# A change to a kernel

A Trainium2 kernel in Tile. Each change is traced through the code before it is run; then its result is given, and at the end why.

## The inputs

From the reference program:

~~~python
D_MODEL = 1024
BATCH = 1
SEQ = 512
DEPTH = 2
DEC_BATCH = 8
DEC_SEQ = 16
PAST_LEN = 512
CHUNK = 64
N_META = 16
Q_BLOCK = 128
EPS = 1e-6
N_AB = (DEPTH + 1) // 2
N_CD = DEPTH // 2
MIX_WIDTH = D_MODEL
S5_WIDTH = D_MODEL // 2
S5_GROUP = 16
G_A = S5_WIDTH // S5_GROUP
P_A = 64
DH_B = 64
H_B = D_MODEL // 256
DV_B = 2 * DH_B
DIFF_QK = H_B * 2 * DH_B
DIFF_V = H_B * DV_B
DH_C = 64
H_C = D_MODEL // 128
FOX_W = H_C * DH_C
FOX_BIAS = 3.0
H_D = D_MODEL // 128
NOPE_D = 64
ROPE_D = 32
V_D = 64
Q_LORA = 3 * D_MODEL // 8
KV_LORA = D_MODEL // 4
ROPE_THETA = 10000.0
D_FF = 256 * ((8 * D_MODEL // 3 + 255) // 256)
AB_IN = S5_WIDTH + 2 * DIFF_QK + DIFF_V
AB_SPLITS = (S5_WIDTH, S5_WIDTH + DIFF_QK, S5_WIDTH + 2 * DIFF_QK)
CD_IN = 3 * FOX_W + H_C + Q_LORA + KV_LORA + ROPE_D
CD_SPLITS = (FOX_W, 2 * FOX_W, 3 * FOX_W, 3 * FOX_W + H_C, 3 * FOX_W + H_C + Q_LORA, 3 * FOX_W + H_C + Q_LORA + KV_LORA)
kernel_name = 'hybrid_streaming_encoder_step'
~~~

The reference program's inputs, by name, type and shape:

~~~text
x_prompt: float32 [1, 512, 1024]
x_sample: float32 [8, 16, 1024]
state_s5_re: float32 [1, 8, 32, 64]
state_s5_im: float32 [1, 8, 32, 64]
cache_diff_k: float32 [1, 8, 512, 4, 128]
cache_diff_v: float32 [1, 8, 512, 4, 128]
cache_fox_k: float32 [1, 8, 512, 8, 64]
cache_fox_v: float32 [1, 8, 512, 8, 64]
cache_fox_logf: float32 [1, 8, 512, 8]
cache_mla_ckv: float32 [1, 8, 512, 256]
cache_mla_kpe: float32 [1, 8, 512, 32]
meta_tokens: float32 [16, 1024]
ffn_norm: float32 [2, 2, 1024]
ffn_w_in: float32 [2, 2, 1024, 5632]
ffn_w_out: float32 [2, 2, 2816, 1024]
mix_norm: float32 [2, 1024]
ab_w_in: float32 [1, 1024, 2048]
ab_w_out: float32 [1, 1024, 1024]
s5_a_re: float32 [1, 32, 64]
s5_a_im: float32 [1, 32, 64]
s5_log_step: float32 [1, 32]
s5_b_re: float32 [1, 32, 64, 16]
s5_b_im: float32 [1, 32, 64, 16]
s5_c_re: float32 [1, 32, 16, 64]
s5_c_im: float32 [1, 32, 16, 64]
s5_d: float32 [1, 512]
s5_glu_w: float32 [1, 512, 512]
s5_glu_b: float32 [1, 512]
diff_q_norm: float32 [1, 64]
diff_k_norm: float32 [1, 64]
diff_lam: float32 [1, 4, 64]
diff_sub_norm: float32 [1, 128]
cd_w_in: float32 [1, 1024, 2216]
cd_w_out: float32 [1, 1024, 1024]
fox_q_norm: float32 [1, 64]
fox_k_norm: float32 [1, 64]
fox_f_bias: float32 [1, 8]
mla_q_a_norm: float32 [1, 384]
mla_q_b: float32 [1, 384, 768]
mla_kv_a_norm: float32 [1, 256]
mla_kv_b: float32 [1, 256, 1024]
mla_q_norm: float32 [1, 96]
mla_k_norm: float32 [1, 96]
~~~

## The kernel

This version passes the check below. Parts that the changes do not touch are left out, as marked.

~~~python
import math
from contextlib import ExitStack
from itertools import chain, islice
import numpy as np
import concourse.bass as bass
import concourse.tile as tile
from concourse import mybir
F = mybir.dt.float32
R = mybir.dt.float32r
I32 = mybir.dt.int32
AF = mybir.ActivationFunctionType
OP = mybir.AluOpType
AX = mybir.AxisListType
PSUM = bass.MemoryType.PSUM
DRAM = bass.MemoryType.DRAM
T = 656
HB = 328
NM = 16
NP = 528
EPS = 1e-6
BIG = 1e30
TILES = [(0, 16)] + [(16 + 128 * i, 128) for i in range(5)]
NS = 173
MAGIC = 12582912.0
INV2PI = 1.0 / (2.0 * math.pi)
PI_C1 = 6.28125
PI_C2 = 0.0019350051879882812
# ... lines 28 to 34 stand in the diff
    for n, k in items:
        d[n] = (o, k)
        o += k
    d["_n"] = o
    return d
PC = _layout(("gain", 48), ("are", 16), ("aim", 16), ("ls", 16), ("d", 16), ("glub", 4), ("sub", 1),
             ("h0re", 128), ("h0im", 128), ("dq", 1), ("fq", 1), ("mq", 1), ("mk", 1))
RA = _layout(("dk", 64), ("lam", 256))
RD = _layout(("fk", 64), ("fb", 8), ("qa", 384), ("kva", 256))
C0 = _layout(("ident", 128), ("diag16", 16))
CA = _layout(("slot", 133), ("live", NS), ("msel", 1))
CB = _layout(("dbase", 528), ("dsamp", 528), ("dmeta", 16), ("cmb", 128))
CD = _layout(("tri", 128), ("tri16", 16), ("edge", 64), ("cos", 96), ("sin", 96), ("samp", 8))
SCAN = _layout(("ET", 256), ("C0", 128), ("C1", 128), ("D", 128), ("cos", NS), ("sin", NS))
def shape_constants():
    f = np.float32
    c = {n: np.zeros((128, l["_n"]), f) for n, l in (("c0", C0), ("ca", CA), ("cb", CB), ("cd", CD))}
    def put(name, a):
        for n, l in (("c0", C0), ("ca", CA), ("cb", CB), ("cd", CD)):
            if name in l:
                o, w = l[name]
                c[n][:a.shape[0], o:o + w] = a.reshape(a.shape[0], w)
    p = np.arange(128)
    put("ident", np.eye(128, dtype=f))
    k = np.arange(528)
    base = np.abs(p[:, None] + 400 - k[None]).astype(f)
    base[:64, 464:] = BIG
    put("dbase", base)
    hh, q16 = p // 32, p % 16
    sl = np.array(SLOPES, f)[hh]
    put("dsamp", sl[:, None] * np.abs(512 + q16[:, None] - k[None]).astype(f))
# ... lines 66 to 78 left out
    slot = np.concatenate([np.arange(133), np.tile(np.arange(5), 8)]).astype(f)
    put("slot", np.tile(slot[:133], (128, 1)))
    put("live", np.tile((slot > 0).astype(f), (128, 1)))
# ... lines 82 to 86 left out
def prepare(i):
# ... lines 88 to 106 left out
    o["cdqkv"] = np.stack([moving(cd[:, 512 * j:512 + 512 * j], 512).reshape(128, 4, 1024).transpose(1, 0, 2)
# ... lines 108 to 123 left out
    o["ckT"] = ck.reshape(8, 512, 2, 128).transpose(0, 3, 2, 1).reshape(8, 128, 1024)
# ... lines 125 to 135 left out
    st = lambda a: a.reshape(16, 2, 64).transpose(1, 2, 0).reshape(128, 16)
# ... lines 137 to 158 left out
    keys = {"dk": "diff_k_norm", "fk": "fox_k_norm", "fb": "fox_f_bias", "qa": "mla_q_a_norm", "kva": "mla_kv_a_norm",
            "lam": "diff_lam"}
    for nm, l in (("ra", RA), ("rd", RD)):
        o[nm] = np.concatenate([i[keys[n]][0].reshape(-1) for n in l if n != "_n"])[None]
# ... lines 163 to 168 left out
def weave(*streams):
    live = [[0.0, i, g, n] for i, (g, n) in enumerate(streams)]
    while live:
        e = min(live, key=lambda e: (e[0], e[1]))
        e[0] += 1.0 / e[3]
        if next(e[2], live) is live:
            live.remove(e)
        else:
            yield
def pipeline(items, n0, n1):
    last = None
    for first, second in items:
        yield from weave((first, n0), (last, n1)) if last else first
        last = second
    yield from last
def jobs(items, n1):
    last = None
    for first, n0, second in items:
        if last:
            next(last)
            yield from weave((first, n0), (last, n1))
        else:
            yield from first
        last = second
    yield from last
def stagger(items):
    items, live = iter(items), []
# ... lines 196 to 210 left out
def wait(n):
    for _ in range(n):
        yield
def run(g):
    for _ in g:
        pass
class Kern:
    def __init__(self, tc, io, dbg=None):
        self.tc, self.nc, self.io, self.dbg = tc, tc.nc, io, dbg
# ... lines 220 to 225 left out
    def pool(self, name, side, bufs=1):
        es = ExitStack()
        return es.enter_context(self.tc.tile_pool(name=name, bufs=bufs, side=side, reuse_waits="tile")), es.close
# ... lines 229 to 260 left out
    def rsqrt(self, y, v, shape):
        nc = self.nc
        t = self.sm.tile(shape, I32, name="rq_t")
        yi = self.sm.tile(shape, I32, name="rq_y")
        b = self.sm.tile(shape, F, name="rq_b")
# ... lines 266 to 272 left out
    def const(self, pool, lay, name, rows=False, queue=None):
        t = pool.tile([128, lay["_n"]], F, name="t_" + name)
        ap = self.io[name]
        (queue or self.nc.scalar).dma_start(t, ap.to_broadcast([128, lay["_n"]]) if rows else ap)
        return {n: t[:, v[0]:v[0] + v[1]] for n, v in lay.items() if n != "_n"}
    def raw(self, ap, n, pool=None):
        t = (pool or self.wp).tile([128, 1056], F, name="wraw", tag="wraw")
# ... lines 280 to 282 left out
        return [(pool or self.wp).tile([128, 1056], R, name=n, tag=n) for n in ("whi", "wlo")]
    def wload(self, ap, n, pool=None, tag="w"):
        return self.wload3(ap, n, pool, tag)[:2]
# ... lines 286 to 289 left out
        raw = pool.tile([128, 1056], F, name="wraw", tag="wraw")[:p, :n]
# ... lines 291 to 310 left out
    def spare(self, k):
        return self.tp.tile([128, T], F, name="sq", tag=("us", "gs")[k % 2])
# ... lines 313 to 321 left out
    def stats(self, rows=True):
# ... lines 323 to 331 left out
        v = self.sm.tile([128, 6], F, name="st_v")
# ... lines 333 to 336 left out
        if not rows:
# ... lines 338 to 403 left out
    def ffn(self, li, gi, last=False, beside=iter(()), w0=None, groups=(5, 5, 4, 4, 4), plain=2, ready=False, then=None):
# ... lines 405 to 429 left out
        def simple(f):
            ps = []
            for i in range(2):
                w = w0[i] if w0 and not f else self.wload(wi[li, f, :, 1024 * i:1024 * i + 1024], 1024)
# ... lines 434 to 484 left out
        def head(f, nxt):
# ... lines 486 to 499 left out
            if nxt:
# ... lines 501 to 512 left out
            if nxt:
# ... lines 514 to 528 left out
        def wout(f0, gs, f=None):
            n = len(gs)
            for o in range(8):
                w = self.wload(wo[li, :, o, f0 * 128:(f0 + n) * 128], n * 128)
# ... lines 533 to 560 left out
        run(beside)
# ... lines 562 to 587 left out
    def evacuated(self, ps, width):
        for t, (s, n) in enumerate(TILES):
            a = self.av.tile([128, 512], F, name="a", tag="a")
# ... lines 591 to 604 left out
    def project_qk(self, src, gain, out, put):
        nc = self.nc
        ps = []
        def finish():
            a = self.evacuate(ps, 512)
            yield
            st = self.sm.tile([128, 6, 8], F, name="qk_st", tag="qk_st", bufs=2)
            nc.vector.memset(st[:, 0], 1.0)
            groups = lambda x: x.rearrange("p (g d) -> p g d", d=64)
            for t in range(6):
                n, w = a[t].shape
                sq = self.ap.tile([128, 512], F, name="qk_sq", tag="sq", bufs=1)[:n, :w]
                nc.scalar.activation(sq, a[t], AF.Square)
                nc.vector.tensor_reduce(st[:n, t, 0:w // 64], groups(sq), op=OP.add, axis=AX.X)
            v = self.sm.tile([128, 48], F, name="qk_v", tag="qk_v", bufs=1)
            nc.vector.tensor_scalar(v, st.rearrange("p a b -> p (a b)"), 1.0 / 64, EPS, op0=OP.mult, op1=OP.add)
            r = self.sm.tile([128, 6, 8], F, name="qk_r", tag="qk_r", bufs=2)
            self.rsqrt(r.rearrange("p a b -> p (a b)"), v, [128, 48])
            for t in range(6):
                n, w = a[t].shape
                av, g = groups(a[t]), w // 64
                nc.vector.tensor_tensor(av, av, r[:n, t, 0:g, None].to_broadcast([n, g, 64]), op=OP.mult)
                if gain is not None:
                    nc.gpsimd.tensor_tensor(av, av, gain[:n, None, :].to_broadcast([n, g, 64]), op=OP.mult)
                    self.put_rows(out, t, a[t])
            for t, (s, n) in enumerate(TILES):
                yield
                b = self.btile()
                bv = b.rearrange("p (c k) -> p c k", c=4)
                if t:
                    for c in range(4):
                        nc.tensor.transpose(bv[:, c, :n], a[t][:n, c * 128:c * 128 + 128], self.ident[:n, :n])
                else:
                    nc.tensor.transpose(b[:, :128], a[0], self.ident)
                    bv = b[:, :128].rearrange("p (c k) -> p c k", c=4)
                put(t, s, n, bv[:, :, :n])
            yield
        return self.project(src, 512, ps), 8, finish()
# ... lines 643 to 653 left out
    def put_q(self, scale):
        nc = self.nc
        def put(t, s, n, b):
            for hf in range(2):
                r, o = slice(64 * hf, 64 * hf + 64), slice(64 - 64 * hf, 128 - 64 * hf)
                if t in (0, 5):
                    w = slice(16 * hf, 16 * hf + 16)
                    out = self.qb[r, :, 8, w] if t == 0 else self.qb[r, :, 0:8, w]
                    i = b[r] if t == 0 else b[r].rearrange("p c (b q) -> p c b q", b=8)
                    nc.scalar.activation(out, i, AF.Copy, scale=scale[r])
                else:
                    hi, lo = (self.qS[x, :, hf, s - 16:s - 16 + n] for x in (r, o))
                    nc.scalar.activation(hi, b[r], AF.Copy, scale=scale[r])
                    nc.vector.scalar_tensor_tensor(lo, b[r], scale[r], hi.bitcast(F), op0=OP.mult, op1=OP.subtract)
        return put
# ... lines 669 to 671 left out
    def project_v(self, src):
        ps = []
        def finish():
            for t, a in enumerate(self.evacuated(ps, 512)):
                self.put_rows(self.dram["VN"], t, a)
            yield
        return self.project(src, 512, ps), 8, finish()
    def put_v(self, out):
        yield from wait(3)
# ... lines 681 to 714 left out
        v.tensor_tensor(lre, p["are"], dt_, op=OP.mult)
# ... lines 716 to 741 left out
        v.tensor_tensor(den, p["are"], p["are"], op=OP.mult)
# ... lines 743 to 762 left out
        def tl(name, sh, bufs=1, dt=F):
# ... lines 764 to 791 left out
        v.scalar_tensor_tensor(f0, self.ca["slot"], self.s5_tl[:, th], f0, op0=OP.mult, op1=OP.add)
# ... lines 793 to 818 left out
        def tl(name, sh, bufs=1, dt=F):
# ... lines 820 to 849 left out
            v.tensor_scalar(mul[:, a], self.ca["live"], self.s5_r4[:, 2 * e + a:2 * e + a + 1], None, op0=OP.mult)
# ... lines 851 to 873 left out
    def s5_glu(self, pool, G, out):
# ... lines 875 to 886 left out
        for o in range(4):
            w = self.wload(self.io["gluw"][o], 512)
# ... lines 889 to 904 left out
    def s5_u(self, us):
# ... lines 906 to 908 left out
        for c in range(4):
            w = self.wload(self.io["abu"][c], 1024)
# ... lines 911 to 938 left out
    def exp_rows(self, S, mn, f=None):
# ... lines 940 to 942 left out
        l = self.sm.tile([128, 1], F, name="l", tag="l", bufs=8)
        nc.scalar.activation(S, S, AF.Exp, bias=mn, scale=-1.0, accum_out=l)
        return l
    def inverse(self, l):
        r = self.sm.tile([128, 1], F, name="rl", tag="rl", bufs=8)
# ... lines 948 to 952 left out
        t = (pool or self.rk).tile([128, 4, 512], F, name="row", tag="row")
# ... lines 954 to 1010 left out
    def diff_rows(self, b, at, pool, lamc):
# ... lines 1012 to 1014 left out
        st = {}
        def scores():
# ... lines 1017 to 1020 left out
            mn = self.sm.tile([128, 1], F, name="mx", tag="mx", bufs=8)
# ... lines 1022 to 1054 left out
    def prompt_pv(self, at, Ps, V, dst):
# ... lines 1056 to 1077 left out
        for blk in range(-1, 4):
            nxt = turn(blk + 1) if blk < 3 else None
            for i in range(len(Ps)):
                nc.tensor.matmul(O[M * i:M * i + M, 128 * geo(blk)[2]:512], V(blk, i), PT[i], start=blk < 0, stop=blk == 3)
            PT = nxt
            yield
        nc.scalar.copy(dst, O)
    def diff_prompt(self, h, at, lamneg, gain):
        nc = self.nc
        P = []
        st = {}
        def scores():
            db = at.tile([128, 528], F, name="db", tag="db", bufs=1)
            nc.vector.tensor_scalar(db, self.ca["dbase"], SLOPES[h], None, op0=OP.mult)
            for j in range(4):
                if j == 2:
                    st["v"] = self.pair_values(self.dram["VN"], h, at, 1)
                for m in range(2):
# ... lines 1096 to 1101 left out
                    mn = self.sm.tile([128, 1], F, name="mx", tag="mx", bufs=8)
# ... lines 1103 to 1118 left out
    def sub_norm(self, at, gain, heads, tiles):
        nc = self.nc
        nt = len(tiles)
        w = len(heads) * nt
        s0, s1 = TILES[tiles[0]][0], sum(TILES[tiles[-1]])
        p = self.btile()
        for i, h in enumerate(heads):
            sq = at.tile([128, 512], F, name="sn_sq", tag="sn_sq", bufs=1)[:, :s1 - s0]
            nc.scalar.activation(sq, self.mo[:, 4 + h, s0:s1], AF.Square)
            for j, t in enumerate(tiles):
                s, n = TILES[t]
                c = i * nt + j
                nc.tensor.matmul(p[:n, c:c + 1], sq[:, s - s0:s - s0 + n], self.ones, start=c == 0, stop=c == w - 1,
                                 skip_group_check=True)
        n = TILES[tiles[0]][1]
        v = self.sm.tile([128, 4], F, name="sn_v", tag="sn_v", bufs=2)[:n, :w]
        nc.vector.tensor_scalar(v, p[:n, :w], 1.0 / 128, EPS, op0=OP.mult, op1=OP.add)
        r = self.sm.tile([128, 4], F, name="sn_r", tag="sn_r", bufs=2)[:n, :w]
        self.rsqrt(r, v, [n, w])
        yield from wait(3)
        for i, h in enumerate(heads):
# ... lines 1140 to 1150 left out
    def out_project(self, src, stages, between):
        first = []
        def products(chunks):
            for k in chunks:
                self.out_take(k)
            for k in chunks:
                for o in range(2):
                    if k == stages[0][0][0]:
                        first.append((self.wload(src[o], 1024), self.mmtile()))
# ... lines 1160 to 1163 left out
        for chunks, g, n in stages:
            run(weave((products(chunks), 2 * len(chunks)), (g, n)))
        self.x = self.mo
        between()
        for o in range(8):
            if o < 2:
                p = first[o][1]
            else:
                p = self.mmtile()
                self.unit(self.wload(src[o], 1024), rhs, 8, p)
# ... lines 1174 to 1180 left out
    def forget_sums(self):
        nc = self.nc
        lf = self.ap.tile([72, 528], F, name="lfs", tag="lfs", bufs=1)
        nc.sync.dma_start(lf[0:64, 0:512], self.io["lfT"])
        for b in range(8):
            nc.sync.dma_start(lf[8 * b:8 * b + 8, 512:528],
                              self.dram["LF"][NP + 16 * b:NP + 16 * b + 16].rearrange("q h -> h q"))
        nc.sync.dma_start(lf[64:72, :], self.dram["LF"][0:NP].rearrange("q h -> h q"))
        nc.vector.tensor_tensor_scan(lf, self.ones[:72].to_broadcast([72, 528]), lf, 0.0, op0=OP.mult, op1=OP.add)
        nc.sync.dma_start(self.dram["FC"], lf[:, None, :].to_broadcast([72, 16, 528]))
        yield
        for j in range(4):
            p = self.btile()
            nc.tensor.matmul(p[:, :8], lf[64:72, 16 + 128 * j:144 + 128 * j], self.ident[64:72, 64:72],
                             start=True, stop=True)
            nc.vector.tensor_copy(self.fq[:, j], p[:, :8])
        yield
    def fox_rows(self, b, at, pool):
        nc = self.nc
        n, s = (528, NP + 16 * b) if b < 8 else (16, 0)
        st = {}
        def scores():
# ... lines 1203 to 1206 left out
            fq = self.sm.tile([128, 1], F, name="fq1", tag="fq1")
            dj = self.sm.tile([128, 16], F, name="dj", tag="dj")
# ... lines 1209 to 1212 left out
            mn = self.sm.tile([128, 1], F, name="mx", tag="mx", bufs=8)
# ... lines 1214 to 1225 left out
    def pair_values(self, src, c, pool, heads=2):
# ... lines 1227 to 1231 left out
        n = 128 // heads
        return lambda blk, i: (vm if blk < 0 else v[:, blk])[:, n * i:n * i + n]
    def fox_prompt(self, c, at):
        Ps = [[], []]
        st = {}
        def scores():
            for i in range(2):
# ... lines 1239 to 1243 left out
                for j in range(4):
                    nk, ps, view = self.prompt_scores(self.half_chunk(c, i), j, self.triR)
                    S = at.tile([128, nk], F, name=f"S{j}", tag=f"S{j}", bufs=4)
                    mn = self.sm.tile([128, 1], F, name="mx", tag="mx", bufs=8)
# ... lines 1248 to 1257 left out
    def mean_rsqrt(self, r, st, n):
        v = self.sm.tile(list(st.shape), F, name="mr_v", tag="mr_v", bufs=2)
# ... lines 1260 to 1273 left out
    def mla_qa(self, gains):
        nc = self.nc
        ps = []
        def finish():
            a = self.evacuate(ps, 384)
            yield
            st = self.sm.tile([128, 6], F, name="qa_st", tag="ml_st", bufs=2)
            nc.vector.memset(st, 1.0)
            for t, (s, n) in enumerate(TILES):
                sq = self.ap.tile([128, 512], F, name="qa_sq", tag="sq", bufs=1)
                nc.scalar.activation(sq[:n, :384], a[t][:n], AF.Square, accum_out=st[:n, t:t + 1])
            r = self.sm.tile([128, 6], F, name="ml_r", tag="ml_r", bufs=2)
            self.mean_rsqrt(r, st, 384)
            for t, (s, n) in enumerate(TILES):
                nc.vector.scalar_tensor_tensor(a[t][:n], a[t][:n], r[:n, t:t + 1], gains["qa"][:n], op0=OP.mult,
                                               op1=OP.mult)
            for t, (s, n) in enumerate(TILES):
                yield
                b = self.btile().rearrange("p (c k) -> p c k", c=4)
                for c in range(3):
                    nc.tensor.transpose(b[:, c, :n], a[t][:n, c * 128:c * 128 + 128], self.ident[:n, :n])
                self.split(self.qaf[0][:, :, s:s + n], self.qaf[1][:, :, s:s + n], b[:, 0:3, :n])
            yield
        return self.project(self.io["cdqa"], 384, ps, True), 8, finish()
    def mla_down(self, gains):
# ... lines 1299 to 1301 left out
        def finish():
            a = self.evacuate(ps, 296)
            yield
            st = self.sm.tile([128, 6], F, name="kv_st", tag="ml_st", bufs=2)
# ... lines 1306 to 1309 left out
            for t, (s, n) in enumerate(TILES):
                nc.vector.tensor_tensor(z[:n, t], a[t][:n, 288:296], gains["fb"][:n], op=OP.add)
                sq = self.ap.tile([128, 512], F, name="kv_sq", tag="sq", bufs=1)
                nc.scalar.activation(sq[:n, :256], a[t][:n, :256], AF.Square, accum_out=st[:n, t:t + 1])
# ... lines 1314 to 1316 left out
            r = self.sm.tile([128, 6], F, name="ml_r", tag="ml_r", bufs=2)
# ... lines 1318 to 1335 left out
            sq = self.ap.tile([128, 512], F, name="kp_sq", tag="sq", bufs=1)
            nc.vector.memset(self.kp2, 1.0)
            for t, (s, n) in enumerate(TILES):
                nc.scalar.activation(sq[:n, :32], kp[:n, t], AF.Square, accum_out=self.kp2[:n, t:t + 1])
            for t, (s, n) in enumerate(TILES):
# ... lines 1341 to 1344 left out
                self.split(self.ckT[0][:, :, s:s + n], self.ckT[1][:, :, s:s + n], b[:, 0:2, :n])
            nc.sync.dma_start(self.dram["CN"], a[5][:, :256])
            for i in range(2):
                nc.gpsimd.tensor_copy(self.ckn[i], self.ckT[i][:, :, NP:T])
            ext = self.ap.tile([128, 512], F, name="kp_x", tag="sq", bufs=1)
# ... lines 1350 to 1356 left out
        return self.project(self.io["cdr"], 296, ps), 8, finish()
# ... lines 1358 to 1366 left out
    def mla_q(self, half, gq):
        nc = self.nc
        c0 = 384 * half
        ps = []
        def up():
            ps.extend(self.accs())
            for k in range(3):
                hi, lo = self.wload(self.io["qb"][:, k, c0:c0 + 384], 384)
                for t, (s, n) in enumerate(TILES):
                    self.mm3(ps[t][:n, :384], [x[:, k, s:s + n] for x in self.qaf], (hi[:, :384], lo[:, :384]), k == 0, k == 2)
                    if t % 2:
                        yield
        def finish():
            a = []
            for t, (s, n) in enumerate(TILES):
                a.append(self.av.tile([128, 512], F, name="mq_a", tag="a")[:n, :384])
                nc.scalar.copy(a[t], ps[t][:n, :384])
            yield
            for t, (s, n) in enumerate(TILES):
                x = a[t].rearrange("p (g d) -> p g d", g=4)
                tmp = self.ap.tile([128, 4, 4, 16], F, name="up_t", tag="up_t", bufs=1)
                self.rope(x[:, :, 64:96], x[:, :, 64:96], t, n, tmp)
                sq = self.ap.tile([128, 512], F, name="mq_sq", tag="sq", bufs=1)[:n, :384]
                nc.scalar.activation(sq, a[t], AF.Square)
                nc.vector.tensor_reduce(self.stq[:n, t, 4 * half:4 * half + 4], sq.rearrange("p (g d) -> p g d", g=4),
                                        op=OP.add, axis=AX.X)
                yield
                b = self.btile().rearrange("p (c k) -> p c k", c=4)
                for c in range(4):
                    nc.tensor.transpose(b[:96, c, :n], x[:, c], self.ident[:n, :n])
                self.stage(self.dram["Q"][4 * half:4 * half + 4, :, s:s + n].rearrange("h d t -> d h t"), b[:96, :, :n], gq)
            yield
        return up(), 9, finish()
    def mla_kv(self):
        nc = self.nc
        a = []
        def up():
            vh, vl = self.wload(self.io["wv"].rearrange("p l n -> p (l n)"), 1024)
            for t, (s, n) in enumerate(TILES):
                ps = self.mmtile()
                for l in range(2):
                    self.mm3(ps[:n, 0], [x[:, l, s:s + n] for x in self.ckT], [w[:, l] for w in self.wk], l == 0, l == 1)
                a.append(self.ap.tile([128, 512], F, name="kv_k", tag="ak", bufs=6))
                nc.scalar.copy(a[t][:n], ps[:n, 0])
                if t < 5:
                    for l in range(2):
                        w = slice(512 * l, 512 * l + 512)
                        self.mm3(ps[:n, 1], [x[:, l, s:s + n] for x in self.ckT], (vh[:, w], vl[:, w]), l == 0, l == 1)
                    self.stage(self.dram["V"][s:s + n, None, :], ps[:n, 1:2])
                yield
        def finish():
            st = self.sm.tile([128, 6, 8], F, name="kv_s8", tag="kv_st", bufs=1)
            nc.vector.memset(st, 1.0)
            for t, (s, n) in enumerate(TILES):
                sq = self.ap.tile([128, 512], F, name="kv_sq", tag="sq", bufs=1)
                nc.scalar.activation(sq[:n], a[t][:n], AF.Square)
                nc.vector.tensor_reduce(st[:n, t], sq[:n].rearrange("p (g d) -> p g d", g=8), op=OP.add, axis=AX.X)
                nc.vector.tensor_scalar(st[:n, t], st[:n, t], self.kp2[:n, t:t + 1], None, op0=OP.add)
            yield
            r = self.sm.tile([128, 6, 8], F, name="kv_r", tag="kv_r", bufs=1)
            self.mean_rsqrt(r.rearrange("p a b -> p (a b)"), st.rearrange("p a b -> p (a b)"), 96)
            nc.gpsimd.tensor_copy(self.rk5, r[:, 5, :, None].to_broadcast([128, 8, 16]))
            for t, (s, n) in enumerate(TILES[:5]):
                for half in range(2):
                    h4 = slice(4 * half, 4 * half + 4)
                    x = self.ap.tile([128, 384], F, name="kv_x", tag="kv_x", bufs=1)[:n].rearrange("p (g d) -> p g d", g=4)
                    rb = r[:n, t, h4, None]
                    nc.vector.tensor_tensor(x[:, :, 0:64], a[t][:n].rearrange("p (g d) -> p g d", g=8)[:, h4],
                                            rb.to_broadcast([n, 4, 64]), op=OP.mult)
                    nc.gpsimd.tensor_tensor(x[:, :, 64:96], self.kp[:n, t, None, :].to_broadcast([n, 4, 32]),
                                            rb.to_broadcast([n, 4, 32]), op=OP.mult)
                    yield
                    b = self.btile().rearrange("p (c k) -> p c k", c=4)
                    for c in range(4):
                        nc.tensor.transpose(b[:96, c, :n], x[:, c], self.ident[:n, :n])
                    self.stage(self.dram["K"][h4, :, s:s + n].rearrange("h d t -> d h t"), b[:96, :, :n])
            yield
        return up(), 6, finish()
# ... lines 1445 to 1448 left out
    def mla_absorb(self):
        nc = self.nc
        q = [x[:96, :1024].rearrange("p (h t) -> p h t", h=8)
             for x in self.wload(self.dram["Q"][:, :, NP:T].rearrange("h d t -> d h t"), 1024)]
        w4 = lambda half: self.wload(self.io["wkT"][:, 4 * half:4 * half + 4].rearrange("p h n -> p (h n)"), 1024)
        nxt = w4(0)
        yield from wait(3)
        for h in range(0, 8, 2):
            if h % 4 == 0:
                (wh, wl), nxt = nxt, w4(1) if h == 0 else None
# ... lines 1459 to 1471 left out
        d = self.sm.tile([128, 8, 16], F, name="rq_d", tag="rq_d", bufs=1)
# ... lines 1473 to 1478 left out
    def exp_scaled(self, S, src, mx, r):
        nc = self.nc
        nm = self.sm.tile([128, 1], F, name="nm", tag="nm", bufs=4)
        nc.vector.tensor_scalar(nm, mx, r, -1.0, op0=OP.mult, op1=OP.mult)
        l = self.sm.tile([128, 1], F, name="l", tag="l", bufs=8)
        nc.scalar.activation(S, src, AF.Exp, bias=nm, scale=r, accum_out=l)
        return l
    def mla_prompt(self, pair, at, get_pool):
# ... lines 1487 to 1489 left out
        st = {}
        def scores():
            pool = get_pool()
            q = [x[:96, :1024].rearrange("p (h t) -> p h t", h=2)
                 for x in self.wload(self.dram["Q"][h2, :, 16:528].rearrange("h d t -> d h t"), 1024, pool, "pq")]
            kv = [x[:96, :1056].rearrange("p (h t) -> p h t", h=2)
                  for x in self.wload(self.dram["K"][h2].rearrange("h d t -> d h t"), 1056, pool, "pk")]
            st["v"] = self.pair_values(self.dram["V"], pair, at)
            yield from wait(3)
            for i in range(2):
                h = 2 * pair + i
                passes = [(q[x][:, i], kv[y][:, i]) for x, y in ((0, 0), (0, 1), (1, 0))]
                for j in range(4):
                    nk, ps, view = self.prompt_scores(passes, j, self.edgeR)
                    mx = self.sm.tile([128, 1], F, name="mx", tag="mx", bufs=8)
# ... lines 1505 to 1514 left out
    def mla_meta(self, at):
# ... lines 1516 to 1526 left out
        self.split(v[0], v[1], vr)
        yield from wait(3)
        p = self.btile()
        for h in range(8):
            self.mm3(p[:16, 16 * h:16 * h + 16], [x[:, h] for x in qk[0]], [x[:, h] for x in qk[1]], True, True)
        S = at.tile([16, 128], F, name="mtS", tag="mtS", bufs=1)
        sv = S.rearrange("p (h k) -> p h k", h=8)
        pv = p[:16, :128].rearrange("p (h k) -> p h k", h=8)
        bc = lambda a: a[:, :, None].to_broadcast([16, 8, 16])
        m = self.sm.tile([16, 2, 8], F, name="mm", tag="mm_m")
        nc.vector.tensor_tensor(sv, pv, bc(self.rq[:16, 0]), op=OP.mult)
        nc.vector.tensor_reduce(m[:, 0], sv, op=OP.max, axis=AX.X)
        nc.vector.tensor_tensor(sv, sv, bc(m[:, 0]), op=OP.subtract)
        nc.scalar.activation(S, S, AF.Exp)
        nc.vector.tensor_reduce(m[:, 0], sv, op=OP.add, axis=AX.X)
        nc.vector.reciprocal(m[:, 1], m[:, 0])
        nc.vector.tensor_tensor(sv, sv, bc(m[:, 1]), op=OP.mult)
        yield from wait(2)
        pt = self.btile()
        for h in range(8):
            nc.tensor.transpose(pt[:16, 16 * h:16 * h + 16], sv[:, h], self.ident[:16, :16])
        PT = [at.tile([16, 128], R, name=f"mtP{i}", tag=f"mtP{i}", bufs=1) for i in range(2)]
        self.split(PT[0], PT[1], pt[:16, :128])
        yield
        o = self.btile()
        for h in range(8):
            w = slice(16 * h, 16 * h + 16)
            self.mm3(o[:64, w], [x[:, 64 * h:64 * h + 64] for x in v], [x[:16, w] for x in PT], True, True)
        for i in range(2):
            nc.vector.tensor_copy(self.mo[64 * i:64 * i + 64, 4:8, 0:16],
                                  o[:64, :128].rearrange("p (c i q) -> p c i q", c=4, i=2)[:, :, i])
# ... lines 1558 to 1582 stand in the diff
            nc.vector.tensor_tensor(st, st, self.kp2p[:, b, :, None].to_broadcast([128, 4, 8]), op=OP.add)
            self.mean_rsqrt(self.kr[:, 32 * b:32 * b + 32], st.rearrange("p a b -> p (a b)"), 96)
    def mla_rows(self, b, at, olT, vpool):
        nc = self.nc
        s = NP + 16 * b
        st_ = {}
        def keys():
            k = self.kload(self.io["ckT"][b], [x[:, :, 16 * b:16 * b + 16] for x in self.ckn])
            rx = at.tile([128, 4, 8, 16], F, name="rx", tag="pPT", bufs=4)
            r = self.kr[:, 32 * b:32 * b + 32].rearrange("p (a b) -> p a b", a=4)
            nc.gpsimd.tensor_copy(rx, r[:, :, :, None].to_broadcast([128, 4, 8, 16]))
            st_.update(k=k, rx=rx)
            yield
        def rest():
            (kh, kl), rx = st_["k"], st_["rx"]
            pr = self.btile()
            for kc in range(4):
                nc.tensor.matmul(pr[:, kc * 128:kc * 128 + 128], rx[:, kc].rearrange("p h q -> p (h q)"), self.ident,
                                 start=True, stop=True)
            rb = at.tile([128, 528], F, name="rb", tag="nf", bufs=2)
            nc.scalar.copy(rb[:, :512], pr)
            pr = self.btile()
            nc.tensor.matmul(pr[:, :16], self.rk5.rearrange("p h q -> p (h q)"), self.ident[:, 16 * b:16 * b + 16],
                             start=True, stop=True)
            nc.scalar.copy(rb[:, 512:], pr[:, :16])
            kraw = at.tile([96, 512], F, name="kraw", tag="rn", bufs=2)
            nc.sync.dma_start(kraw[64:96], self.io["kpT"][:, b])
            kp = [at.tile([96, 528], R, name=f"kpt{i}", tag="fb", bufs=2) for i in range(2)]
            self.split(kp[0][64:96, :512], kp[1][64:96, :512], kraw[64:96])
            for i in range(2):
                nc.gpsimd.tensor_copy(kp[i][64:96, 512:], self.kp5[i][64:96, 16 * b:16 * b + 16])
# ... lines 1614 to 1623 left out
            mx = self.sm.tile([128, 1], F, name="mx", tag="mx", bufs=8)
# ... lines 1625 to 1649 left out
            f = self.btile()
            for l in range(2):
                nc.tensor.transpose(f[:, l * 128:l * 128 + 128], Os[:, l * 128:l * 128 + 128], self.ident)
            fv = f[:, :256].rearrange("p (l h q) -> p l h q", l=2, h=8)
            w = slice(16 * b, 16 * b + 16)
            for l in range(2):
                self.split(olT[0][:, l, :, w], olT[1][:, l, :, w], fv[:, l])
            yield
        return keys(), rest()
    def mla_values(self, olT):
        nc = self.nc
        vh, vl = self.wload(self.io["wv"].rearrange("p l n -> p (l n)"), 1024)
        for c in range(4):
            p = self.btile()
            for l in range(2):
                w = slice(512 * l + 128 * c, 512 * l + 128 * c + 128)
                self.mm3(p[:, :256], (vh[:, w], vl[:, w]),
                         [o[:, l, 2 * c:2 * c + 2].rearrange("p h t -> p (h t)") for o in olT], l == 0, l == 1)
            for hf in range(2):
                r = slice(64 * hf, 64 * hf + 64)
                nc.vector.tensor_copy(self.mo[r, 4 + c, NP:T], p[r, 128 * hf:128 * hf + 128])
def build(tc, io, stage=99, dbg=None):
    k = Kern(tc, io, dbg)
    nc = tc.nc
    es = ExitStack()
    L, Rr = "left", "right"
    cp = es.enter_context(tc.tile_pool(name="c", bufs=1))
    k.sm = es.enter_context(tc.tile_pool(name="sm", bufs=2))
    k.wp = es.enter_context(tc.tile_pool(name="w", bufs=2))
    k.psum(3, 2)
    k.p = k.const(cp, PC, "pc")
    k.c = k.const(cp, C0, "c0")
# ... lines 1682 to 1687 stand in the diff
              "G": dr.tile([4, 128, 4, NS], F, name="G"), "LF": dr.tile([T, 8], F, name="LF"),
              "M": dr.tile([128, 4, T], F, name="M"), "S": dr.tile([16, 128, SCAN["_n"]], F, name="S"), "FC": dr.tile([72, 16, 528], F, name="FC"),
              "Q": dr.tile([8, 96, T], F, name="Q"), "K": dr.tile([8, 96, NP], F, name="K"),
              "V": dr.tile([NP, 512], F, name="V"), "VN": dr.tile([T, 512], F, name="VN"),
              "CN": dr.tile([128, 256], F, name="CN")}
    k.hp, close_h = k.pool("h0", L)
    k.htp, close_ht = k.pool("ht0", L)
    k.gp, close_g = k.pool("g0", L, bufs=5)
    k.tp, close_t = k.pool("t0", L, bufs=1)
    k.wx, close_wx = k.pool("wx0", L)
    k.psum_ffn()
    cap, close_ca = k.pool("ca", Rr)
    xp, close_x = k.pool("x0", Rr)
    k.x = xp.tile([128, 8, T], F, name="x")
    w0 = []
    for c in range(8):
        nc.sync.dma_start(k.x[:, c], io["xT"][:, c])
        if c in (0, 7):
            w0.append(k.wload(io["wi"][0, 0, :, 1024 * len(w0):1024 * len(w0) + 1024], 1024))
    k.ca = k.const(cap, CA, "ca", queue=nc.sync)
    ra = k.const(cap, RA, "ra", rows=True, queue=nc.sync)
    tp, close_tab = k.pool("tab", Rr)
    def tables():
        k.s5_prep(cap)
        yield
        for e in range(16):
            yield from k.s5_tables(tp, e)
    k.ffn(0, 0, beside=chain(wait(1), tables()), w0=w0, groups=(4, 4, 4, 4, 3, 3), plain=3, then=k.spill)
    close_tab()
    close_wx()
    close_t()
# ... lines 1719 to 1745 left out
    for c in range(8):
        k.square(c, k.hp.tile([128, T], F, name="sq", tag="rs"))
# ... lines 1748 to 1750 left out
    k.av = k.ap
# ... lines 1752 to 1756 left out
    def ahead(pool):
        yield from wait(6)
        k.load_wk(pool)
        yield from wait(4)
        k.past_squares(pool)
        yield from wait(4)
        k.ahead["dkT", 0] = k.row_load("dkT", 0)
        yield
    def s5():
        for e in range(8):
            while k.nu <= e // 2:
                yield
            yield from k.s5_scan(sp, e, k.dram["U"], k.dram["G"])
        close_s()
        nc.sync.dma_start(io["o_s5"], k.s5o)
        k.np, k.close_np = k.pool("np", Rr)
        k.rk, k.close_rk = k.pool("rk0", Rr)
        gp, close_gl = k.pool("glu", Rr)
        yield from wait(6)
        yield from weave((k.s5_glu(gp, k.dram["G"], k.dram["M"]), 20), (ahead(k.np), 16))
        close_gl()
        yield
    qg = cap.tile([128, 1], F, name="qg")
    nc.vector.tensor_scalar(qg, k.p["dq"], -0.125, None, op0=OP.mult)
    projections = jobs([k.project_qk(io["abqkv"][1], ra["dk"], io["o_dk"], k.put_k),
                        k.project_qk(io["abqkv"][0], None, None, k.put_q(qg)),
                        k.project_v(io["abqkv"][2])], 8)
    run(weave((chain(k.s5_u(k.ap), projections), 50), (s5(), 50)))
    close_a()
    close_h()
    mop, close_mo = k.pool("mo0", L)
# ... lines 1788 to 1801 stand in the diff
    sp, close_s = k.pool("ms0", Rr)
    k.out_start(sp)
    late = [k.sub_norm(at, subg, (0, 1, 2, 3), (t,)) for t in (0, 5)]
    if stage == 2:
        run(weave(*((g, 4) for g in late), (tail, 13)))
        nc.sync.dma_start(io["o_yT"], k.mo)
        close_at(); close_mo(); close_s(); k.close_np(); close_qk(); close_ca(); k.ps_close(); es.close()
        return
    next(tail)
    late = weave((islice(tail, 7), 7), *((g, 4) for g in late))
    def between():
        close_at()
        k.hp, k.close_h = k.pool("h1", L)
        k.open_h(1)
    k.out_project(io["abo"], [((0, 1), late, 15), ((2, 3, 4, 5, 6), tail, 5), ((7,), iter(()), 1)], between)
    close_s()
    k.close_np()
    close_qk()
    close_ca()
    cdp, close_cd = k.pool("cd", Rr)
    k.cd = k.const(cdp, CD, "cd")
    rd = k.const(cdp, RD, "rd", rows=True)
    k.rk, close_rk = k.pool("rk1", Rr, bufs=2)
    k.gp, close_g = k.pool("g1", L, bufs=6)
    k.htp, close_ht = k.pool("ht1", L)
    k.wx, close_wx = k.pool("wx1", L)
    k.tp, close_t = k.pool("t1", L, bufs=2)
    k.psum_ffn()
    def then(c):
        if c == 0:
            k.open_h(2)
        k.chunk(c, k.spare(c))
# ... lines 1834 to 1853 left out
    for c in range(8):
        k.chunk(c, k.hp.tile([128, T], F, name="sq", tag="sq"))
    k.first_tokens()
    close_mo()
    mlp, close_ml = k.pool("ml", L)
    k.ckn = two(mlp, [128, 2, 128], "ckn")
    k.kp5 = two(mlp, [96, 128], "kp5")
    k.kp = mlp.tile([128, 6, 32], F, name="kp")
    k.fq = mlp.tile([128, 4, 8], F, name="fq")
    k.kp2 = mlp.tile([128, 6], F, name="kp2")
    k.rk5 = mlp.tile([128, 8, 16], F, name="rk5")
    k.stq = mlp.tile([128, 6, 8], F, name="stq")
    k.rq = mlp.tile([128, 6, 8], F, name="rq")
    k.rqs = mlp.tile([128, 8], F, name="rqs")
    qg = mlp.tile([128, 2], F, name="qg")
    nc.vector.tensor_tensor(qg[:, 0:1], k.p["mq"], k.p["mk"], op=OP.mult)
    nc.vector.tensor_scalar(qg[:, 0:1], qg[:, 0:1], 96.0 ** -0.5, None, op0=OP.mult)
    nc.vector.tensor_scalar(qg[:, 1:2], k.p["fq"], -0.125, None, op0=OP.mult)
    gq = qg[:96, 0:1]
    nc.vector.memset(k.stq, 1.0)
    vp, close_v = k.pool("v1", L)
    qkp, close_qk = k.pool("qk1", L)
    k.qk_tiles(vp, qkp)
    qap, close_qa = k.pool("qa", L)
    flat = k.qS.rearrange("p c a n -> p (c a n)")
    k.qaf = [flat[:, 2048 * i:2048 * i + 3 * T].rearrange("p (c t) -> p c t", c=3) for i in range(2)]
    k.ckT = two(qap, [128, 2, T], "ckT")
    k.load_wk(qap)
    k.ap, close_a = k.pool("a1", L)
    k.av, close_av = k.pool("av", L, bufs=6)
    k.share = True
# ... lines 1885 to 1893 stand in the diff
    close_qa()
    close_h()
    mop, close_mo = k.pool("mo1", Rr)
    k.mo = mop.tile([128, 8, T], F, name="mo")
    at, close_at = k.pool("at1", Rr, bufs=3)
    k.psum(2, 4)
    rest = ExitStack()
    late = lambda name, side: rest.enter_context(k.tc.tile_pool(name=name, bufs=1, side=side, reuse_waits="tile"))
    def rows():
        rp, close_rp = k.pool("rp1", Rr, bufs=2)
        yield from wait(8)
        yield from stagger(chain(*k.fox_rows(b, at, rp)) for b in range(9))
        close_rp()
        pool = late("wk", Rr)
        k.qlat = [k.rk.tile([128, 2, 8, 8, 16], R, name="qlat" + i, tag="row") for i in "hl"]
        k.qpe = two(pool, [96, 8, 8, 16], "qpe")
        yield from k.mla_absorb()
        mp, close_mp = k.pool("mt", Rr)
        yield from k.mla_meta(mp)
        close_mp()
        pool = late("ol", Rr)
        olT = two(pool, [128, 2, 8, 128], "olT")
        yield from stagger(chain(*k.mla_rows(b, at, olT, pool)) for b in range(8))
        k.mla_values(olT)
    pp = []
    def pair_pool():
        if not pp:
            close_qk()
            pp.extend(k.pool("pp", L))
        return pp[0]
    items = chain((k.fox_prompt(c, at) for c in range(4)), (k.mla_prompt(p, at, pair_pool) for p in range(4)))
    pairs, tail = all_but_last(items, 11, 8)
    run(weave((rows(), 110), (pairs, 127)))
# ... lines 1927 to 1929 left out
    if stage in (4, 5):
        run(tail)
# ... lines 1932 to 1960 left out
def kernel(**inputs):
# ... lines 1962 to 1965 left out
    io = {}
    for name, a in arrays.items():
        io[name] = nc.dram_tensor(name, a.shape, mybir.dt.from_np(a.dtype), kind="ExternalInput").ap()
# ... lines 1969 to 1973 left out
    return finish({n: r["o_" + n] for n in OUTS})
def finish(r):
# ... lines 1976 to 1985 left out
~~~

## The check

Each version is built for the chip and then run in the instruction-level simulator with its race detector on. The run must end, and the outputs must be finite and agree with the reference within bounds. A version can fail by a data race, a semaphore race, a deadlock, NaN or inf, wrong values, a read of memory that it has not written, or a refusal by the build. The simulator fills memory that was never written with NaN and refuses most reads of bytes that still belong to an earlier tile. Tile gives a tile its slot at its first write; tiles of one tag take their slots in the order in which the code first writes them, while other ready work may be reordered; a deadlock over slots is found when the kernel is built.

## Change 1, to the kernel above

~~~diff
--- before.py
+++ after.py
@@ -28,7 +28,8 @@
 PI_C3 = 2.0 * math.pi - PI_C1 - PI_C2
 PI_LIM = 3.1415925
 SLOPES = [2.0 ** (-2.0 * (h + 1)) for h in range(4)]
-FGROUPS = (6, 6, 5, 5)
+NB = 4
+WB = 12
 KORDER = (0, 2, 4, 6, 1, 3, 5, 7)
 def _layout(*items):
     d, o = {}, 0
@@ -1558,25 +1559,25 @@
         yield
     def past_squares(self, pool):
         nc = self.nc
-        kp2 = self.kp2p = pool.tile([128, 8, 4], F, name="kp2p")
+        kp2 = self.kp2p
         w = self.raw(self.io["kpn"].rearrange("p b k d -> p (b k d)"), 1024)[:, :1024]
         nc.scalar.activation(w, w, AF.Square)
         nc.vector.tensor_reduce(kp2.rearrange("p b k -> p (b k)"), w.rearrange("p (a d) -> p a d", d=32), op=OP.add,
                                 axis=AX.X)
-    def past_norms(self, pool):
-        nc = self.nc
-        nxt = self.wload(self.io["ckT"][0], 1024)
+    def past_norms(self, pool, tag, b0, b1):
+        nc = self.nc
+        nxt = self.wload(self.io["ckT"][b0], 1024)
         yield
-        for b in range(8):
+        for b in range(b0, b1):
             kh, kl = nxt
-            nxt = self.wload(self.io["ckT"][b + 1], 1024) if b < 7 else None
-            st = pool.tile([128, 4, 8], F, name="kst", tag="kst", bufs=2)
+            nxt = self.wload(self.io["ckT"][b + 1], 1024) if b < b1 - 1 else None
+            st = self.sm.tile([128, 6, 8], F, name="kst", tag="qk_st", bufs=2)[:, :4]
             for kc in range(4):
                 p = self.btile()
                 for l in range(2):
                     c = slice(512 * l + 128 * kc, 512 * l + 128 * kc + 128)
                     self.mm3(p, (kh[:, c], kl[:, c]), [x[:, l] for x in self.wk], l == 0, l == 1)
-                sq = pool.tile([128, 8, 64], F, name="ksq", tag="ksq", bufs=1)
+                sq = pool.tile([128, 512], F, name="ksq", tag=tag).rearrange("p (h d) -> p h d", h=8)
                 nc.scalar.activation(sq, p.rearrange("p (h d) -> p h d", h=8), AF.Square)
                 nc.vector.tensor_reduce(st[:, kc], sq, op=OP.add, axis=AX.X)
                 yield
@@ -1682,6 +1683,7 @@
     k.ident = k.c["ident"]
     k.ones = cp.tile([128, 1], F, name="ones")
     k.kr = cp.tile([128, 256], F, name="kr")
+    k.kp2p = cp.tile([128, 8, 4], F, name="kp2p")
     nc.vector.memset(k.ones, 1.0)
     dr = es.enter_context(tc.tile_pool(name="dr", bufs=1, space=DRAM))
     k.dram = {"X": dr.tile([128, 8, T], F, name="X"), "U": dr.tile([4, 128, 4, NS], F, name="U"),
@@ -1788,14 +1790,14 @@
     k.mo = mop.tile([128, 8, T], F, name="mo")
     k.psum(2, 4)
     at, close_at = k.pool("at0", L, bufs=3)
-    norms = k.past_norms(k.np)
+    norms = k.past_norms(k.np, "ksq", 0, NB)
     next(norms)
     rp, close_rp = k.pool("rp0", Rr, bufs=2)
     for b in range(2):
         k.ahead["dv", b] = k.row_load("dv", b, rp)
     rows = chain(wait(8), stagger(chain(*k.diff_rows(b, at, rp, lamc)) for b in range(9)))
     heads, tail = all_but_last((k.diff_prompt(h, at, lamneg, subg) for h in range(4)), 9, 13)
-    run(weave((rows, 54), (heads, 77), (chain(wait(4), norms), 36)))
+    run(weave((rows, 54), (heads, 77), (chain(wait(4), norms), 4 + 4 * NB)))
     nc.sync.dma_start(k.mo[:, 0:4], k.dram["M"])
     close_rp()
     k.close_rk()
@@ -1885,9 +1887,10 @@
     for b in range(2):
         k.ahead["fkT", b] = k.row_load("fkT", b)
     keys, n, finish = k.project_qk(io["cdqkv"][1], rd["fk"], io["o_fk"], k.put_k)
-    run(jobs([k.mla_qa(rd), k.mla_down(rd), (keys, n, chain(finish, k.forget_sums())), k.mla_kv(),
-              k.mla_q(0, gq), k.mla_q(1, gq), k.project_qk(io["cdqkv"][0], None, None, k.put_q(qg[:, 1:2])),
-              k.project_v(io["cdqkv"][2])], 8))
+    j = jobs([k.mla_qa(rd), k.mla_down(rd), (keys, n, chain(finish, k.forget_sums())), k.mla_kv(),
+                 k.mla_q(0, gq), k.mla_q(1, gq), k.project_qk(io["cdqkv"][0], None, None, k.put_q(qg[:, 1:2])),
+                 k.project_v(io["cdqkv"][2])], 8)
+    run(weave((j, 100), (chain(wait(WB), k.past_norms(k.av, "a", NB, 8)), 5 * WB)))
     k.mean_rsqrt(k.rq.rearrange("p a b -> p (a b)"), k.stq.rearrange("p a b -> p (a b)"), 96)
     close_av()
     close_a()
~~~

### Trace

1. The diff, in order.
 - `FGROUPS` goes; `NB = 4` and `WB = 12` come.
 - `past_squares` writes `self.kp2p`, no longer a tile of its pool.
 - `past_norms` takes `tag, b0, b1`. Its statistics move to `self.sm` tag `qk_st` (`bufs=2`, `[:, :4]` of `[128, 6, 8]`). Its squares become `[128, 512]` under the given pool and tag.
 - `build` makes `kp2p` in `cp`.
 - The first phase runs blocks 0 to 3 with pool `k.np`, tag `ksq`, and weight `4 + 4 * NB` = 20.
 - The second phase weaves `jobs(...)` (weight 100) with 12 empty steps and blocks 4 to 7, squares in `k.av` tag `a`, weight 60.

2. New names. Does any printed line still use `FGROUPS`? None does; `k.ffn` has `groups=` defaults, and the omitted lines cannot be checked. `kp2p` is 128 bytes per partition in `cp`, which closes only with `es`. `past_squares` writes all of it in `ahead(k.np)` before either phase reads `self.kp2p[:, b, :, None]`. `self.wk` is loaded anew by `k.load_wk(qap)` before the second weave, and `close_qa()` follows it. `k.kr` is in `cp`, and blocks 0 to 7 all get written before `mla_rows`. These reads have writers.

3. Shapes. `[:, :4]` of `[128, 6, 8]` gives 32 contiguous floats, so `"p a b -> p (a b)"` is legal, and `mean_rsqrt` gets 32 columns as before. `sq` of 512 columns viewed as 8 by 64 matches the view of `p`. ScalarE reads PSUM and VectorE reduces in SBUF; both are allowed.

4. First phase. Tag `ksq` now takes the pool's `bufs`, and `k.pool("np", Rr)` defaults to 1, equal to the old `bufs=1`. `qk_st` has no other writer there, since the projections are over. The weave weight alters only the interleaving. Nothing fails here.

5. Tag `qk_st` in the second phase. `project_qk` writes its `st` and reads it for the last time in one stretch without a yield. A block's `kst` may span it, so at most one lasting and one short tile compete for two slots. This closes.

6. Tag `a`, six slots. `self.av.tile([128, 512], F, name="a", tag="a")` is made once for each of six `TILES` by the evacuation, and `finish` keeps all six until the transposes. Can a square enter between the evacuation and the first release? Nothing in the weave prevents it, so the calls must be counted.

7. The count for `jobs`, taking eight yields for each projection as the stated 8 says (the body of `project` is left out). Calls 1 to 8 are the `mla_qa` projection. Call 9 does `next(last)`, the evacuation, and the first step of the `mla_down` projection. Finish and projection then alternate. Call 10 reaches the first yield of the t loop, call 12 transposes tile 0, and calls 14, 16, 18, 20 and 22 do tiles 1 to 5. Call 24 ends that weave, evacuates `mla_down`, and starts the next projection. Call 25 runs its statistics. Call 27 is the earliest at which the transposes of tile 0 can be traced, given a yield per tile; part of that finish is left out.

8. The count for the norms. A step costs 1/60 against 0.01, so step k comes after floor(100(k-1)/60)+1 calls. Steps 1 to 12 are empty and step 13 loads block 4. Step 14 (kc 0) comes after 22 calls, step 15 (kc 1) after 24, step 16 (kc 2) after 25 or 26 depending on rounding of the tie, and step 17 (kc 3) after 27.

9. So kc 0's square precedes the six tiles of `mla_down` in tag order and can get a slot released by `mla_qa`. The squares of kc 1 and kc 2 come after the six `mla_down` tiles and before any transpose of them is traced. Each square needs one of those six slots to come free, and every tile stays held until its transposes into `ckT`.

10. Could the transposes simply be scheduled ahead? Other ready work may be, so a single waiting square is harmless. But the transposes need `self.btile()`, and tiles of that tag are first written in code order. The `btile` of kc 1 and of kc 2 come before that of transpose 0. How many slots are there? `k.psum(3, 2)` against `k.psum(2, 4)` with two-bank tiles (`ps[:n, 0]`, `ps[:n, 1]`) both add up to the 8 banks that the Trainium skill's PSUM page gives per partition. Six accumulators need three such tiles, leaving two banks for `btile`. The body of `psum` and what `k.share` does are left out, so two is inferred from these numbers.

11. The ring then closes. The products of kc 1 and kc 2 fill both `btile` slots. Each is freed by `nc.scalar.activation(sq, p..., AF.Square)`, whose `sq` needs a slot of tag `a`. That slot needs a transpose of a `mla_down` tile, which needs a third `btile`. No reordering breaks it, because first writes within each tag stay in code order. This is a deadlock over slots, found at build.

12. Is it tied to the exact counts? The gap from evacuation to first transpose is about three calls and norm steps come each 1.67 calls, so two products usually fall inside. An extra yield in `mla_down`'s hidden lines would widen the gap.

13. The weights add pressure. `nxt = self.wload(self.io["ckT"][b + 1], 1024) if b < b1 - 1 else None` holds blocks 4 and 5 together, while `k.wp` has `bufs=2`. If projections take the same tag, the last weight of `mla_down` waits for block 4's kc 3, whose `btile` waits for squares ordered after that evacuation. This is a second possible ring; the projection's loads are left out.

14. Weighing. Data flow, lifetimes of `kp2p`, `kr` and `wk`, and operand rules hold, and tile tracking orders the accesses, so a race or an unwritten read is unlikely. The first fault expected is the ring between tag `a` and the two `btile` slots around the `mla_down` evacuation. The forecast is a deadlock at build; the hidden PSUM helper is the main doubt.

Verdict before the run: it deadlocks (chance of passing: 20 in 100).

### Result

The version deadlocked.

~~~text
DeadlockException: Deadlock detected!
Tile row_21649 (needed by I-21650, InstDMACopy from kernel.py::955) is waiting for a slot of tag 'row' (without tag= or offset=, a tile's tag is its name) of pool 'rk1' (bufs=2); all of that tag's slots are held by row_18940, row_18942.
Tile whi_19438 (needed by I-19440, InstTensorCopy from kernel.py::252) is waiting for a slot of tag 'whi' (without tag= or offset=, a tile's tag is its name) of pool 'w' (bufs=2); all of that tag's slots are held by whi_19352, whi_19388.
Tile ksq_19468 (needed by I-19469, InstActivation from kernel.py::1581) is waiting for a slot of tag 'a' of pool 'av' (bufs=6); all of that tag's slots are held by a_19421, a_19423, a_19425, a_19427, a_19429, a_19431.
Tile wraw_19686 (needed by I-19687, InstDMACopy from kernel.py::292) is waiting for a slot of tag 'wraw' (without tag= or offset=, a tile's tag is its name) of pool 'w' (bufs=2); all of that tag's slots are held by wraw_19436, wraw_19639.
Tile pb_19624 (needed by I-19625, InstMatmult from kernel.py::1345) is waiting for a slot of tag 'b' of pool 'psB6' (bufs=2); all of that tag's slots are held by pb_19461, pb_19595.
If the tiles on a line above must be live at the same time, raise bufs= for their tag or give some of them another tag.
  line 1974, in kernel: with tile.TileContext(nc) as tc:
~~~

## Trying a fix

Step 11 found the ring: `ksq_19468` waits for tag `a`, full of `a_19421` to `a_19431`, while the transpose's `pb_19624` waits behind `pb_19461` and `pb_19595`. Step 13's pressure shows in `whi_19438`: `whi_19352` and `whi_19388` are likely blocks 4 and 5. Both holds need removing.

~~~diff
--- before.py
+++ after.py
@@ -1565,5 +1565,5 @@
         nc.vector.tensor_reduce(kp2.rearrange("p b k -> p (b k)"), w.rearrange("p (a d) -> p a d", d=32), op=OP.add,
                                 axis=AX.X)
-    def past_norms(self, pool, tag, b0, b1):
+    def past_norms(self, b0, b1):
         nc = self.nc
         nxt = self.wload(self.io["ckT"][b0], 1024)
@@ -1571,5 +1571,4 @@
         for b in range(b0, b1):
             kh, kl = nxt
-            nxt = self.wload(self.io["ckT"][b + 1], 1024) if b < b1 - 1 else None
             st = self.sm.tile([128, 6, 8], F, name="kst", tag="qk_st", bufs=2)[:, :4]
             for kc in range(4):
@@ -1578,7 +1577,9 @@
                     c = slice(512 * l + 128 * kc, 512 * l + 128 * kc + 128)
                     self.mm3(p, (kh[:, c], kl[:, c]), [x[:, l] for x in self.wk], l == 0, l == 1)
-                sq = pool.tile([128, 512], F, name="ksq", tag=tag).rearrange("p (h d) -> p h d", h=8)
-                nc.scalar.activation(sq, p.rearrange("p (h d) -> p h d", h=8), AF.Square)
+                sq = p.rearrange("p (h d) -> p h d", h=8)
+                nc.scalar.activation(sq, sq, AF.Square)
                 nc.vector.tensor_reduce(st[:, kc], sq, op=OP.add, axis=AX.X)
+                if kc == 3 and b < b1 - 1:
+                    nxt = self.wload(self.io["ckT"][b + 1], 1024)
                 yield
             nc.vector.tensor_tensor(st, st, self.kp2p[:, b, :, None].to_broadcast([128, 4, 8]), op=OP.add)
@@ -1791,5 +1792,5 @@
     k.psum(2, 4)
     at, close_at = k.pool("at0", L, bufs=3)
-    norms = k.past_norms(k.np, "ksq", 0, NB)
+    norms = k.past_norms(0, NB)
     next(norms)
     rp, close_rp = k.pool("rp0", Rr, bufs=2)
@@ -1891,5 +1892,5 @@
                  k.mla_q(0, gq), k.mla_q(1, gq), k.project_qk(io["cdqkv"][0], None, None, k.put_q(qg[:, 1:2])),
                  k.project_v(io["cdqkv"][2])], 8)
-    run(weave((j, 100), (chain(wait(WB), k.past_norms(k.av, "a", NB, 8)), 5 * WB)))
+    run(weave((j, 100), (chain(wait(WB), k.past_norms(NB, 8)), 5 * WB)))
     k.mean_rsqrt(k.rq.rearrange("p a b -> p (a b)"), k.stq.rearrange("p a b -> p (a b)"), 96)
     close_av()
~~~

Squares formed in place in PSUM need no slot of tag `a`, so each `btile` is freed within its own step. Loading the next block only after kc 3's products leaves one norm weight live across a yield, and the other slot of `whi` serves the projections. No space is added. The doubt is whether a left-out projection line keeps two weights, or both `btile` slots, across a yield; otherwise code order can always advance. Chance of passing: 82 in 100.

The patched version passed the check.

The run confirms that the two edits together end the deadlock; neither was tested alone, so it does not show that both holds needed removing, as the try says. The patched version was not run on a chip. The patch cures the fault and keeps the split of the blocks and the weave. It gives up the early load of the next block's weight and the sharing of tag `a`. The try guessed that `whi_19352` and `whi_19388` are blocks 4 and 5; the message names no owners.

## Why change 1 failed

The deciding rule comes from the stated check: one tag's tiles are first written in code order, so neither the square nor the transpose can overtake its own tag, whatever else is reordered.

Before the change, squares had a tag of their own, `tag="ksq", bufs=1`, in the pool `k.np`, and `run(jobs(...))` kept norm products out of the projections. Tag `a` and the `b` slots were then never wanted by both in one phase.

On a chip. The build stops while the instructions are being ordered, so no program exists and nothing reaches a chip.

The trace in hindsight. Steps 9 to 11 decided it and hold. Step 13 is false in the weight it names: the evacuated tiles already held their slots, so the products of `mla_down` were traced before the blocked weight, which is numbered after them and is likely the next projection's first.

Step 10 inferred two `btile` slots with `psum` left out, and the message prints that count. Step 7 assumed eight yields per projection and left-out lines of `mla_down`; the outcome fits both. Step 13's second ring leaned on unseen loads. The message confirms the shortage of weight slots, not a separate ring, and the patched version removed both holds at once, so no run shows whether the shortage alone would have deadlocked. That kc 2's product owns the second `b` slot, `pb_19595`, is only likely, since the message names no owner.

To carry over. When a generator is woven into another and borrows its tag, list the slots the host holds across its yields, then check whether the borrower also holds a second scarce tag that the host needs to release the first.
